# A change to a kernel

A Trainium2 kernel in raw Bass. Each change is traced through the code before it is run; then its result is given, and at the end why.

## The inputs

From the reference program:

~~~python
D_MODEL = 2048
BATCH = 1
SEQ = 256
DEPTH = 1
MIX_WIDTH = D_MODEL
ATTN_WIDTH = MIX_WIDTH // 2
CONV_WIDTH = MIX_WIDTH - ATTN_WIDTH
N_HEADS = 8
HEAD_DIM = ATTN_WIDTH // N_HEADS
QK_DIM = HEAD_DIM // 2
CONV_K = 3
D_FF = ((8 * D_MODEL + 3 * 256 - 1) // (3 * 256)) * 256
N_BUCKETS = 32
MAX_DISTANCE = 128
Q_BLOCK = 128
NORM_EPS = 1e-6
SUBLN_EPS = 1e-5
IN_COLS = 3 * ATTN_WIDTH + 3 * CONV_WIDTH
N_META = 16
HEAD_DIM_2 = 64
RWKV_HEADS = 16
RWKV_WIDTH = RWKV_HEADS * HEAD_DIM_2
FOX_HEADS = 16
FOX_WIDTH = FOX_HEADS * HEAD_DIM_2
DECAY_LORA = 96
AAA_LORA = 96
GATE_LORA = 256
D_FF_2 = -(-8 * D_MODEL // (3 * 256)) * 256
RMS_EPS = 1e-6
GN_EPS = 64e-5
ATTN_SCALE = HEAD_DIM_2 ** -0.5
RWKV_SPLITS = (RWKV_WIDTH, 2 * RWKV_WIDTH, 3 * RWKV_WIDTH,
               3 * RWKV_WIDTH + DECAY_LORA, 3 * RWKV_WIDTH + DECAY_LORA + AAA_LORA)
RWKV_COLS = 3 * RWKV_WIDTH + DECAY_LORA + AAA_LORA + GATE_LORA
FOX_SPLITS = (FOX_WIDTH, 2 * FOX_WIDTH, 3 * FOX_WIDTH)
def setup_inputs(seed=0):
    out = dict(first_inputs(seed))
    for name, value in second_inputs(seed + 1).items():
        if name != "x":
            out[name + "_2"] = value
    return out
def setup_inputs(seed=0):
    import zlib
    import numpy as np
    out = dict(_drawn_inputs(seed))
    spreads = {}
    factors = {'lambda_q1': 3.548,
     'lambda_q2': 56.63,
     'norm1_g_2': 2.999,
     'rwkv_w2_2': 8.0,
     'rwkv_a0_2': 7.363,
     'rwkv_k_k_2': 64.0,
     'rwkv_k_a_2': 5.288,
     'rwkv_gn_w_2': 30.381,
     'rwkv_gn_b_2': 64.0,
     'fox_q_norm_g_2': 8.0,
     'fox_k_norm_g_2': 8.0,
     'norm2_g_2': 8.0}
    for name, (base, spread) in spreads.items():
        noise = np.random.default_rng([zlib.crc32(name.encode()), seed]).standard_normal(out[name].shape)
        drawn = base * np.exp(spread * noise) if base else spread * noise
        out[name] = __import__('jax').numpy.asarray(drawn.astype(out[name].dtype))
    for name, factor in factors.items():
        out[name] = (out[name] * factor).astype(out[name].dtype)
    return out
~~~

## The kernel

This version passes the check below. Parts that the changes do not touch are left out, as marked.

~~~python
import itertools
import math
from contextlib import ExitStack
import numpy as np
import concourse.bass as bass
from concourse import mybir
P = 128
D = 2048
SEQ = 256
META = 16
TOK = META + SEQ
KT = D // P
FF = 5632
FT = FF // P
HEADS = 8
# ... lines 16 to 18 left out
BUCKETS = 32
MAX_DIST = 128
CT = 1024 // P
LANES = 16
RHD = 64
# ... lines 24 to 34 left out
MASKED = -1e30
# ... lines 36 to 44 left out
def constants():
    p = np.arange(P)
    parts = {}
# ... lines 48 to 60 left out
    parts["ident_blocks"] = i == j
    parts["room"] = np.zeros((P, 640))
    parts["chunk_starts"] = np.ones((P, META + 2 * P + 3))
    parts["chunk_starts"][:, [0, META + 1, META + P + 2]] = 0
    k = np.arange(TOK)[None, :]
    parts["fox_mask"] = np.where(k <= P + META + p[:, None], 0.0, MASKED)
    sel = np.zeros((P, 46))
    sel[:64, 14], sel[64:, 15] = 1, 1
    parts["half_to_row"] = sel
    sel = np.zeros((P, 15))
# ... lines 71 to 77 stand in the diff
    nf = np.maximum(n, exact).astype(np.float32)
    large = exact + (np.log(nf / np.float32(exact)) / np.float32(math.log(MAX_DIST / exact))
                     * np.float32(BUCKETS - exact)).astype(np.int32)
    bucket = np.where(n < exact, n, np.minimum(large, BUCKETS - 1))
    hot = np.zeros((P, dist.size))
    hot[bucket, np.arange(dist.size)] = 1
    parts["bucket_hot"] = hot
    parts["line_mask"] = np.tile(np.where(dist >= 0, 0.0, MASKED), (P, 1))
# ... lines 86 to 92 left out
class Order:
    def __init__(self, sem, steps):
        self.sem, self.steps, self.next = sem, {s: n + 1 for n, s in enumerate(steps)}, 0
        assert len(self.steps) == len(steps)
    def did(self, step):
        self.next += 1
        assert self.steps[step] == self.next, (step, self.steps[step], self.next)
        return self.sem, 1
    def after(self, step):
        return self.sem, self.steps[step]
# ... lines 103 to 109 left out
        self.u1 = first_unit + iters * len(units)
        self.t1 = first_tile + iters * tiles_per_iter
def transformer_pair_kernel(nc, a, out, table_at):
    ctx = ExitStack()
    with ctx:
        sb = lambda name, shape, dt=F32: ctx.enter_context(nc.sbuf_tensor(name, shape, dt))
        sem = lambda name: ctx.enter_context(nc.semaphore(name))
# ... lines 117 to 121 left out
        res = sb("res", [P, KT, TOK])
        n_tab = max(e for n, (b, e) in table_at.items() if n not in ("bucket_hot", "line_mask"))
        tab = sb("tab", [P, n_tab])
        T = {n: tab[:, b:e] for n, (b, e) in table_at.items() if e <= n_tab}
        vec = sb("vec", [P, 2, P])
        rstd = sb("rstd", [P, TOK])
        inv = sb("inv", [P, TOK])
        ones = sb("ones", [P, P])
        lam = sb("lam", [P, 8])
# ... lines 131 to 139 stand in the diff
        tables_in = itertools.count()
        arena = sb("arena", [P, ARENA])
        psum = ctx.enter_context(nc.psum_tensor("psum", [P, 8, 512], F32))
        def area(at, *shape):
# ... lines 144 to 146 left out
                v = v.rearrange("p (a b) -> p a b", b=shape[1])
            elif len(shape) == 3:
                v = v.rearrange("p (a b c) -> p a b c", b=shape[1], c=shape[2])
            return v
# ... lines 151 to 167 stand in the diff
        def va(col):
            return vec[:, 0, col:col + 1]
        def vb(col):
            return vec[:, 1, col:col + 1]
        X = slice(META, TOK)
# ... lines 173 to 181 left out
        def rows(w, col):
# ... lines 183 to 202 left out
            ("fox", 24, tiles_of(w_in2, [FOX0 + P * n for n in range(24)]), 1),
# ... lines 204 to 209 left out
        L, u, t, d, n_side = {}, 0, 0, 0, 0
# ... lines 211 to 229 left out
        unit_used = sem("unit_used")
# ... lines 231 to 262 left out
        def unit_hi(lin, i, s, halves=range(2)):
# ... lines 264 to 268 left out
            wait(nc.scalar, unit_used, u - 1)
# ... lines 270 to 748 left out
        class Post(GroupNorm):
# ... lines 750 to 753 left out
            def rows(self, g, b):
# ... lines 755 to 956 left out
        def start_sp_late():
# ... lines 958 to 962 left out
            for n, name in enumerate(("lambda_q1", "lambda_k1", "lambda_q2", "lambda_k2")):
                sp.dma_start(lam_in[:, n, :], a[name].broadcast_to([P, QK])).then_inc(s_lam, 16)
        lines = area(3 * D + 800 + 256 + 8, HEADS, SEQ + P - 1)
        def start_pe_x(g):
# ... lines 967 to 981 left out
            if g == 0:
                pe.wait_ge(s_rows[0], 16 * ROWS0)
                pe.transpose(psum[:, 0, 0:P], rows_in[:, 0], ident).then_inc(*start_pe.did("vec0"))
        def start_pe_vec1():
# ... lines 986 to 989 left out
            pe.transpose(psum[:, 6, 0:P], rows_in[:, 1], ident).then_inc(*start_pe.did("vec1"))
        def start_pe_lines(n):
# ... lines 992 to 995 left out
            for h in (2 * n, 2 * n + 1):
                if h >= 2:
                    pe.wait_ge(*start_dve.after(("line", h - 2)))
                pe.matmul(psum[:, 6 + h % 2, 0:SEQ + P], bias_r[:, h:h + 1].broadcast_to([2 * BUCKETS, P]),
                          hot_r, start=True, stop=True) \
# ... lines 1001 to 1037 left out
        def start_dve_vec1():
# ... lines 1039 to 1050 left out
            for n in range(2):
                rows = slice(n * BUCKETS, (n + 1) * BUCKETS)
                v.tensor_copy(hot_r[rows, 0:SEQ + P - 1], line_tab[0:BUCKETS, 0])
                v.tensor_copy(hot_r[rows, SEQ + P - 1:SEQ + P], line_tab[0:BUCKETS, 0, 0:1])
            v.tensor_copy(bias_r[0:BUCKETS, :], bias_in[0:BUCKETS, :]).then_inc(*start_dve.did("bias_hi"))
# ... lines 1056 to 1059 left out
        def start_dve_lines(n):
# ... lines 1061 to 1065 left out
            if n == 1:
                v.wait_ge(*start_act.after("exp_lambda"))
                v.scalar_tensor_tensor(out=lam[:, 4:5], in0=lam[:, 2:3], scalar=LAMBDA_INIT,
                                       in1=lam[:, 3:4], op0=ALU.add, op1=ALU.subtract) \
# ... lines 1070 to 1073 left out
        bias = area(14336, 2, SEQ)
        s_buf = area(14848, 2, 768)
        e_buf = area(16384, 2, 768)
        wt_buf = area(17920, 2, 384)
# ... lines 1078 to 1084 stand in the diff
            at_act_steps += [("exp", i)] * (i < H)
            if i < H:
                at_dve_steps += [(n, i) for n in ("s0", "s", "max0", "max", "neg",
                                                  "rsum", "rlam", "t0", "t", "w0", "w")]
        conv_steps = lambda *tiles: [(f"conv{t}", j) for j in tiles for t in (1, 2)]
# ... lines 1090 to 1096 stand in the diff
        at_pe = Order(sem("attn_pe"), at_pe_steps)
        at_act = Order(sem("attn_act"), at_act_steps)
        at_dve = Order(sem("attn_dve"), at_dve_steps)
        conv_z = sem("conv_z")
        mx, sums, rs = small[:, 0:8], small[:, 8:16], small[:, 16:24]
        rows_sm = small2[0:H, 0:SEQ]
        CONV_DST = [gc_t, hc_t, gb_t]
        n_side_conv = L["conv"].iters
        def mixer_pe(side):
            pe = nc.tensor
            pe.wait_ge(*start_dve.after(("line", H - 1)))
            side(4)
            pe.wait_ge(proj_done, L["w_in"].iters)
            for n in range(4):
# ... lines 1111 to 1113 left out
                mm.then_inc(*at_pe.did(("v", n)))
            side(2)
            for i in range(H + 2):
                if i < H:
                    if i < 2:
                        pe.wait_ge(*at_act.after(("v", 2 * i + 1)))
# ... lines 1120 to 1128 left out
                    mm.then_inc(*at_pe.did(("scores", i)))
                if i >= 2:
                    h = i - 2
                    pe.wait_ge(*at_act.after(("wt", h)))
                    if h >= 1:
                        pe.wait_ge(*at_act.after(("osq", h - 1)))
# ... lines 1135 to 1138 left out
                    pe.matmul(o[:, P:SEQ], v_tok[:, 1, hc], ws[:, SEQ:SEQ + P], start=False,
                              stop=True, skip_group_check=True).then_inc(*at_pe.did(("o", h)))
                if 1 <= i <= H:
# ... lines 1142 to 1144 left out
                    wt = psum[:, 4]
                    pe.transpose(wt[:, 0:P], w[:, 0:P], ident)
                    pe.transpose(wt[:, P:2 * P], w[:, P:2 * P], ident)
                    pe.transpose(wt[:, 2 * P:3 * P], w[:, 2 * P:3 * P], ident) \
                        .then_inc(*at_pe.did(("wt", h)))
                side({0: 12, H - 1: 14, H: 6, H + 1: 4}.get(i, 18))
            pe.wait_ge(*at_act.after(("osq", H - 1)))
            for h in range(H):
                mm = pe.matmul(psum[0:H, 1, 0:SEQ], T["tile_to_row"][:, 7 - h:15 - h], k_t[:, h],
# ... lines 1154 to 1165 stand in the diff
        def mixer_conv_sum():
            pe = nc.tensor
            for j in (0, 2, 4, 6, 7):
                if j < 6:
                    pe.wait_ge(*at_dve.after(("qsum", j // 2)))
                else:
                    pe.wait_ge(*at_act.after(("csq", 3)))
                mm = pe.matmul(psum[:, 5, 0:SEQ], ones[:, :], gc_t[:, j], start=j == 0, stop=j == CT - 1)
            mm.then_inc(*at_pe.did("csum"))
        def mixer_act(side):
            s = nc.scalar
            side(4)
            for n in range(4):
                s.wait_ge(*at_pe.after(("v", n)))
                s.activation(v_tok[:, n // 2, (n % 2) * 512:(n % 2 + 1) * 512], psum[:, n, :],
                             ACT.Copy).then_inc(*at_act.did(("v", n)))
            side(2)
            for i in range(H + 2):
                if i >= 2:
                    h = i - 2
                    s.wait_ge(*at_pe.after(("o", h)))
                    s.activation(q_t[:, h], psum[:, 5, 0:SEQ], ACT.Copy) \
                        .then_inc(*at_act.did(("o", h)))
                    s.activation(k_t[:, h], psum[:, 5, 0:SEQ], ACT.Square) \
                        .then_inc(*at_act.did(("osq", h)))
                if 1 <= i <= H:
                    h = i - 1
                    s.wait_ge(*at_pe.after(("wt", h)))
                    s.activation(wt_buf[:, h % 2], psum[:, 4, 0:384], ACT.Copy) \
                        .then_inc(*at_act.did(("wt", h)))
                if i < H:
# ... lines 1197 to 1207 left out
                    mm.then_inc(*at_act.did(("exp", i)))
                side({0: 7, H - 1: 9, H: 6, H + 1: 4}.get(i, 13))
            table(ACT.Sqrt)
            for j in range(CT):
                s.wait_ge(conv_z, j + 1)
                s.activation(gc_t[:, j], hc_t[:, j], ACT.Copy, scale=va(W_CONV + 2 * CT + j)) \
# ... lines 1214 to 1220 stand in the diff
                s.activation(gc_t[:, 2 * n:2 * n + 2], gb_t[:, 2 * n:2 * n + 2], ACT.Square) \
                    .then_inc(*at_act.did(("csq", n)))
            def c_hi(j):
# ... lines 1224 to 1236 left out
            s.activation(rstd[:, X], inv[:, X], ACT.Sqrt).then_inc(*at_act.did("crstd"))
            for j in range(4):
                c_hi(j)
            unit_hi(L["w_out"], 0, 2)
            for j in range(4, CT):
# ... lines 1242 to 1247 stand in the diff
                    v.wait_ge(*at_pe.after(("scores", i)))
                    v.wait_ge(bias_loaded[i % 2], 16 * (i // 2 + 1))
                    if i >= 2:
                        v.wait_ge(*at_pe.after(("wt", i - 2)))
# ... lines 1252 to 1274 left out
                    v.wait_ge(*at_act.after(("exp", i)))
# ... lines 1276 to 1295 left out
            def conv(*tiles):
                for j in tiles:
                    v.wait_ge(*at_act.after(("y", j)))
# ... lines 1299 to 1312 left out
            v.wait_ge(*at_pe.after("osum"))
            v.tensor_scalar(rows_sm, psum[0:H, 1, 0:SEQ], 1.0 / HD, SUBLN_EPS, ALU.mult, ALU.add) \
                .then_inc(*at_dve.did("ovar"))
# ... lines 1316 to 1321 stand in the diff
                v.scalar_tensor_tensor(out=v_t[:, j], in0=q_t[:, j], scalar=lam[:, 5:6],
                                       in1=psum[:, 2 + j % 4, 0:SEQ], op0=ALU.mult,
                                       op1=ALU.mult).then_inc(*at_dve.did(("a", j)))
# ... lines 1325 to 1333 left out
            def square_sum(n):
                v.wait_ge(*at_act.after(("csq", n)))
# ... lines 1336 to 1349 left out
            v.wait_ge(*at_pe.after("csum"))
# ... lines 1351 to 1354 left out
            v.wait_ge(*at_act.after("crstd"))
# ... lines 1356 to 1374 left out
        def part_lo_n(name, src, k, nth):
            nc.vector.wait_ge(act_hi_ready, ACT_BASE[name] + nth + 1)
            nc.vector.tensor_tensor(act_lo[:, k, X], src, act_hi[:, k, X].bitcast(F32),
                                    ALU.subtract).then_inc(act_lo_ready, 1)
        def mixer_pool():
            g = nc.gpsimd
            g.wait_ge(*start_dve.after(("line", HEADS - 1)))
# ... lines 1382 to 1405 left out
        PIECES = [slice(0, META), slice(META, META + P), slice(META + P, TOK)]
# ... lines 1407 to 1446 left out
        state, state_h = place(RHD), place(2, RHD)
# ... lines 1448 to 1452 left out
        rows_kk = small2[0:LANES]
        def zt(n):
            return z[:, n, 1:ZP]
        lora_w = (LORA, LORA, P, P)
# ... lines 1457 to 1463 stand in the diff
        INV_ACT = ["raw0", "p2", "r1t", "s8", "v16", "s16", "v32", "s32", "x64", "v128", "x128"]
        rw_dve_steps += [(n, 0) for n in ("ld", "mid", "run")]
        for j in range(8):
            rw_dve_steps += [(n, j) for n in ("a", "t1", "kf", "kkn", "rk")] + [("yc", j - 1)] * (j > 0)
            rw_dve_steps += [(n, j) for n in ["b", "bh", "kh", "ah", "rh", "bv"] + INV_DVE
                             + ["u1", "sd", "s1", "sh2", "x2", "u2"]]
            rw_dve_steps += [(n, j + 1) for n in ("ld", "mid") if j < 7] + [("ys", j)]
            rw_dve_steps += [("run", j + 1)] if j < 7 else [("yc", 7)]
        rw_dve_steps += ["yvar", "yinv", "ylo"]
# ... lines 1473 to 1489 left out
        rd, ra, rp = (Order(sem(n), s) for n, s in (("rwkv_dve", rw_dve_steps), ("rwkv_act", rw_act_steps),
# ... lines 1491 to 1506 left out
        def rwkv_pool():
            g = nc.gpsimd
            w2, a2, g2, w0 = a["rwkv_w2_2"][0], a["rwkv_a2_2"][0], a["rwkv_g2_2"][0], a["rwkv_w0_2"]
            def slices(j):
                b, c = j % 2, slice(j * P, (j + 1) * P)
                if j >= 2:
                    g.wait_ge(*rp.after(("logits", j - 2)))
# ... lines 1514 to 1516 left out
            def gate_slices(j):
                b, c = j % 4, slice(j * P, (j + 1) * P)
                if j >= 4:
                    g.wait_ge(*rp.after(("out", j - 4)))
                elif j >= 2:
                    g.wait_ge(*rp.after(("logits", 7)))
# ... lines 1523 to 1531 left out
            for t in range(24):
# ... lines 1533 to 1535 left out
                g.wait_ge(acc_free, L["fox"].t0 + t + 1)
# ... lines 1537 to 1552 left out
        def rwkv_pe(side):
            pe = nc.tensor
            for j in range(8):
# ... lines 1556 to 1559 left out
                if j == 7:
                    mm.then_inc(*rp.did("kksum"))
                else:
                    mm.then_inc(kk_used, 1)
            def front(j):
                b = j % 2
                pe.wait_ge(loaded_w2[b], 48 * (j // 2 + 1))
                if j == 0:
                    pe.wait_ge(*ra.after("tanh"))
                    pe.wait_ge(*rd.after("kkvar"))
                    pe.wait_ge(*rd.after(("z", 25)))
                pe.matmul(psum[:, 0, 0:TOK], w2s[0:LORA + 1, b], tw[0:LORA + 1, :], start=True, stop=True)
                pe.matmul(psum[:, 1, 0:TOK], a2s[0:LORA, b], z[0:LORA, 25, 1:ZP], start=True, stop=True) \
                    .then_inc(*rp.did(("logits", j)))
                if j == 0:
# ... lines 1575 to 1581 stand in the diff
                pe.wait_ge(*rd.after(("rk", j)))
                pe.matmul(psum[:, 0, 0:TOK], T["head_sum"], diff[:, 0], start=True, stop=True) \
                    .then_inc(*rp.did(("bonus", j)))
                side(3)
                pe.wait_ge(*rd.after(("kh", j)))
                c1 = PIECES[1]
                for n, src in enumerate((bh[:, c1], kh[:, c1], zt(16 + j)[:, c1], zt(16 + j)[:, PIECES[2]])):
                    pe.transpose(psum[:, 1, n * P:(n + 1) * P], src, ident)
                hs = [slice(h * RHD, (h + 1) * RHD) for h in range(2)]
# ... lines 1591 to 1594 left out
                mm.then_inc(*rp.did(("toks", j)))
# ... lines 1596 to 1608 left out
                mm.then_inc(*rp.did(("blocks", j)))
                def gram(n, c):
# ... lines 1611 to 1620 left out
                    if c:
                        mm.then_inc(*rp.did((f"gram{n}", j)))
                side(7)
                def product(bank, l, r_, step, nq=5):
# ... lines 1625 to 1628 left out
                    mm.then_inc(*rp.did((step, j)))
# ... lines 1630 to 1660 left out
                mm.then_inc(*rp.did(("v64", j)))
                pe.matmul(psum[:, 0, 2 * RHD:3 * RHD], gm0.rearrange("p n t -> p (n t)"), tokm[:, 2],
                          start=True, stop=True).then_inc(*rp.did(("x0", j)))
# ... lines 1664 to 1669 left out
                mm.then_inc(*rp.did(("x64t", j)))
# ... lines 1671 to 1674 left out
                mm.then_inc(*rp.did(("x64", j)))
# ... lines 1676 to 1678 left out
                mm.then_inc(*rp.did(("u0", j)))
# ... lines 1680 to 1683 left out
                for h in heads:
# ... lines 1685 to 1688 left out
                    mm.then_inc(*rp.did((("v128", h), j)))
# ... lines 1690 to 1694 left out
                mm.then_inc(*rp.did(("s0", j)))
                side(1)
                def chunk_x(c):
# ... lines 1698 to 1700 left out
                    pe.matmul(psum[:, 0, 0:P], ar[:, 0, PIECES[c + 1]], state_h.rearrange("p h v -> p (h v)"),
                              start=False, stop=True, skip_group_check=True) \
                        .then_inc(*rp.did((f"x{c + 1}", j)))
                for h in heads:
# ... lines 1705 to 1712 left out
                    mm.then_inc(*rp.did((("x128", h), j)))
                for c in range(2):
# ... lines 1715 to 1724 left out
                    mm.then_inc(*rp.did((f"u{c + 1}", j)))
# ... lines 1726 to 1745 left out
                    mm.then_inc(*rp.did(("y1s1" if c == 0 else "y2", j)))
# ... lines 1747 to 1750 left out
                pe.matmul(psum[:, 3, 0:SEQ], T["head_center"], ys, start=True, stop=True) \
                    .then_inc(*rp.did(("yc", j)))
            side(8)
            pe.wait_ge(*ra.after("ysq"))
            for j in range(8):
                mm = pe.matmul(psum[0:LANES, 0, 0:SEQ], T["half_to_row"][:, 14 - 2 * j:30 - 2 * j],
                               y_sq[:, j], start=j == 0, stop=j == 7)
            mm.then_inc(*rp.did("ysum"))
            side(8)
            pe.wait_ge(*rd.after("ylo"))
            for j in range(8):
                b, g2 = j % 2, gate_w[j % 4]
                pe.wait_ge(loaded_g2[j % 4], 16 * (j // 4 + 1))
# ... lines 1764 to 1770 stand in the diff
                side(2)
        kk_used = sem("kk_used")
        shifts = (shift, a_t, kf)
# ... lines 1774 to 1776 left out
        def shifted(n):
            rows = rows_of(n)
# ... lines 1779 to 1786 left out
        def lerp(n):
            v, rows = nc.vector, rows_of(n)
# ... lines 1789 to 1809 left out
        def rwkv_act(side):
# ... lines 1811 to 1831 left out
            s.wait_ge(*rd.after("kkinv"))
            root_hi(rows_kk, TOK).then_inc(*ra.did("kkr"))
            pick_lanes(0).then_inc(*ra.did(("pick", 0)))
            table(ACT.Tanh)
            for j in range(8):
# ... lines 1837 to 1856 left out
                if j < 7:
                    s.wait_ge(*rp.after(("kkspread", j)))
                    pick_lanes(j + 1).then_inc(*ra.did(("pick", j + 1)))
# ... lines 1860 to 1919 left out
            root_hi(rows_kk[:, 0:SEQ], SEQ).then_inc(*ra.did("yr"))
            for j in range(8):
                if j > 0:
                    s.wait_ge(*rp.after(("out", j - 1)))
                pick_lanes(j).then_inc(*ra.did(("ypick", j)))
                side(2)
        def rwkv_dve(side):
# ... lines 1927 to 1935 left out
            v.memset(inv64, 0.0)
            v.tensor_scalar(half_a0[:, :], vec[:, 1, V_A0:V_A0 + 8], 0.5, None, ALU.mult)
            for n in range(24, 28):
# ... lines 1939 to 1945 stand in the diff
            v.wait_ge(*rd.after("kkvar"))
            v.reciprocal(rows_kk, rows_kk).then_inc(*rd.did("kkinv"))
            v.wait_ge(*ra.after("kkr"))
            root_lo(rows_kk, TOK).then_inc(*rd.did("kklo"))
# ... lines 1950 to 1961 left out
            def centered(j):
                v.wait_ge(*rp.after(("yc", j)))
# ... lines 1964 to 1967 left out
            for j in range(8):
# ... lines 1969 to 1975 left out
                v.tensor_scalar(kf, a_t, 1.0, vb(V_KA + j), ALU.subtract, ALU.mult).then_inc(*D_("t1"))
# ... lines 1977 to 1979 left out
                v.wait_ge(*rp.after(("kkspread", j)))
# ... lines 1981 to 1999 left out
                v.wait_ge(*rp.after(("toks", j)))
# ... lines 2001 to 2012 left out
                v.wait_ge(*rd.after("gm_zero"))
# ... lines 2014 to 2055 left out
                v.tensor_copy(xs[0:PAIR, 0], psum[0:PAIR, 0, 2 * RHD:3 * RHD]).then_inc(*D_("x0"))
# ... lines 2057 to 2061 left out
                v.tensor_copy(us[0:PAIR, 0], psum[0:PAIR, 0, 3 * RHD:4 * RHD]).then_inc(*D_("u0"))
# ... lines 2063 to 2112 left out
            v.wait_ge(*rp.after("ysum"))
# ... lines 2114 to 2119 left out
            root_lo(rows_y, SEQ).then_inc(*rd.did("ylo"))
            side(8)
            for j in range(8):
                yj = zt(j)[:, META:TOK]
                v.wait_ge(*rp.after(("out", j)))
# ... lines 2125 to 2142 left out
        vtm, lft, c_tok = place(P), place(3, LANES), place(2, LANES)
# ... lines 2144 to 2148 left out
        c_neg = small2[64:64 + LANES]
        C_ROW = (RHD, 0)
        qn = [inv[:, 0:SEQ], tab[:, table_at["head_sum"][0]:table_at["head_center"][1]]]
        kn = [scan_tab[:, 768:768 + TOK], sum_sq]
        c_rows = sem("c_rows")
# ... lines 2154 to 2167 stand in the diff
            fp_steps += [(n, j - 1) for n in (("wt", "v", "o") if j == 8 else ("wt", "o")) if j]
        fd, fa, fp = (Order(sem(n), s) for n, s in (("fox_dve", fd_steps), ("fox_act", fa_steps),
                                                    ("fox_pe", fp_steps)))
        rows_qk = small2[0:32 + LANES]
        qk_rows = (slice(0, LANES), slice(32, 32 + LANES))
        def fox_dve_f():
            v = nc.vector
            v.tensor_tensor(flk[fr], psum[fr, 4, 0:TOK], rstd[fr, :], ALU.mult).then_inc(*fd.did("f1"))
            v.wait_ge(fox_bias_loaded, 16)
            v.wait_ge(*fd.after("f1"))
            v.tensor_scalar(flk[fr], flk[fr], f_bias[fr, 0:1], None, ALU.add).then_inc(*fd.did("f2"))
        def fox_dve_abs():
            v = nc.vector
            v.wait_ge(*fd.after("f2"))
            v.tensor_scalar(fl2[fr], flk[fr], 0.0, None, ALU.min).then_inc(*fd.did("fmin"))
            v.wait_ge(*fd.after("fmin"))
            v.scalar_tensor_tensor(out=fl2[fr], in0=fl2[fr], scalar=-2.0, in1=flk[fr], op0=ALU.mult,
                                   op1=ALU.add).then_inc(*fd.did("fabs"))
        def fox_dve_log():
            v = nc.vector
            v.wait_ge(*fa.after("fln"))
            v.scalar_tensor_tensor(out=flk[fr], in0=flk[fr], scalar=0.0, in1=fl2[fr], op0=ALU.min,
                                   op1=ALU.subtract).then_inc(*fd.did("flog"))
        def fox_dve(side):
# ... lines 2192 to 2194 left out
            v.wait_ge(*fp.after("lft"))
            v.tensor_copy(lft[0:META, 0:1], psum[0:META, 1, 0:LANES].unsqueeze(1))
            v.tensor_copy(lft[:, 1:3], psum[:, 1, LANES:3 * LANES].rearrange("p (a b) -> p a b", a=2)) \
                .then_inc(*fd.did("lft"))
            side(8)
            v.wait_ge(*fp.after("ctok"))
            v.tensor_scalar(c_neg, psum[0:LANES, 2, 0:TOK], -1.0, None, ALU.mult) \
# ... lines 2202 to 2207 stand in the diff
            v.wait_ge(*fd.after("qkvar"))
            v.reciprocal(rows_qk, rows_qk).then_inc(*fd.did("qkinv"))
            for t, h in ((qn[0], 1), (kn[0], 1), (qn[1], 0), (kn[1], 0)):
                ins = v.memset(t[h * RHD:(h + 1) * RHD], 0.0)
            ins.then_inc(*fd.did("zeros"))
            v.wait_ge(*fd.after("zeros"))
            v.memset(qn[0][C_ROW[0]:C_ROW[0] + 1], 1.0)
# ... lines 2215 to 2221 stand in the diff
                    v.wait_ge(*fp.after(("spread", j)))
                    hs = [slice(h * RHD, (h + 1) * RHD) for h in range(2)]
                    for h, r in enumerate(hs):
# ... lines 2225 to 2227 left out
                    for h, r in enumerate(hs):
# ... lines 2229 to 2232 left out
                if j > 0:
                    fs, fsum, frs = (t[(j - 1) % 2] for t in (fs_s, per(fsum_s), per(frs_s)))
                    v.wait_ge(*fa.after(("exp", j - 1)))
                    v.reciprocal(frs, fsum).then_inc(*fd.did(("rs", j - 1)))
                    v.wait_ge(*fd.after(("rs", j - 1)))
# ... lines 2238 to 2241 left out
                    ins.then_inc(*fd.did(("w", j - 1)))
# ... lines 2243 to 2252 left out
                v.wait_ge(*fp.after(("scores", j)))
                if j >= 2:
                    v.wait_ge(*fp.after(("wt", j - 2)))
# ... lines 2256 to 2264 left out
                v.wait_ge(*fd.after(("s21", j)))
                v.tensor_reduce(fmx[:, 0::2], fs[:, :, 0:N1], AX, ALU.max).then_inc(*D_("max1"))
                v.tensor_reduce(fmx[:, 1::2], fs[:, :, N1:], AX, ALU.max).then_inc(*D_("max2"))
                v.wait_ge(*fd.after(("max2", j)))
# ... lines 2269 to 2272 left out
        def fox_pool():
            g = nc.gpsimd
            g.wait_ge(*fd.after("ones"))
            for j in range(8):
                if j:
                    g.wait_ge(*fp.after(("scores", j - 1)))
# ... lines 2279 to 2281 left out
        def fox_act_f():
            s = nc.scalar
            s.wait_ge(*fd.after("fabs"))
            s.activation(fl2[fr], fl2[fr], ACT.Exp, scale=-1.0).then_inc(*fa.did("fexp"))
            s.wait_ge(*fa.after("fexp"))
            s.activation(fl2[fr], fl2[fr], ACT.Ln, bias=1.0).then_inc(*fa.did("fln"))
        def fox_act(side):
            s = nc.scalar
            s.wait_ge(*rd.after(("y3", 7)))
            s.wait_ge(fox_loaded, 48)
            s.activation(fsq[0], fq, ACT.Square).then_inc(*fa.did("qsq"))
# ... lines 2293 to 2300 stand in the diff
                for h in range(2):
                    for b, part in enumerate((fs[:, h, 0:N1], fs[:, h, N1:])):
                        n = 2 * h + b
                        ins = s.activation(part, part, ACT.Exp, bias=fmx[:, n:n + 1],
                                           accum_out=fsum[:, n:n + 1])
                ins.then_inc(*fa.did(("exp", j)))
            def values(j):
                s.wait_ge(*fp.after(("v", j)))
                s.activation(vt.rearrange("p a b -> p (a b)"), psum[:, 2, 0:2 * P], ACT.Copy)
                s.activation(vtm[0:META], psum[0:META, 2, 2 * P:3 * P], ACT.Copy) \
                    .then_inc(*fa.did(("v", j)))
            def weights(j):
                s.wait_ge(*fp.after(("wt", j)))
                s.activation(fwt, psum[:, 0:2, 0:384], ACT.Copy)
                s.activation(fwm[0:META], psum[0:META, 3, :].rearrange("p (h t) -> p h t", h=2),
                             ACT.Copy).then_inc(*fa.did(("wt", j)))
            def outs(j):
                s.wait_ge(*fp.after(("o", j)))
# ... lines 2319 to 2324 stand in the diff
                    if j == 7:
                        exps(7)
                    weights(j - 1)
# ... lines 2328 to 2347 left out
            for k in range(8, KT):
                if k == KT - 1:
                    s.wait_ge(*fa.after(("o", 7)))
                part_hi("branch", y_src(k), k, X)
        def fox_pe(side):
            pe = nc.tensor
            pe.wait_ge(*fd.after("flog"))
            for n, t in enumerate(PIECES):
                rows = t.stop - t.start
                mm = pe.transpose(psum[0:rows, 1, n * LANES:(n + 1) * LANES], flk[fr, t],
                                  ident[fr, 32:32 + LANES])
            mm.then_inc(*fp.did("lft"))
            side(4)
            pe.wait_ge(*fd.after("lft"))
            tri = T["gram_mask"][:, P:2 * P]
            for n, t in enumerate(PIECES):
                for b in range(n + 1):
                    rows = PIECES[b].stop - PIECES[b].start
# ... lines 2366 to 2370 left out
            mm.then_inc(*fp.did("ctok"))
            side(4)
            pe.wait_ge(*fa.after("ksq"))
            for j in range(8):
                for n, rows in enumerate((slice(0, 32), qk_rows[1])):
                    at = 14 - 2 * j
                    mm = pe.matmul(psum[rows, 0, 0:TOK],
                                   T["half_to_row"][:, at:at + rows.stop - rows.start],
# ... lines 2379 to 2385 stand in the diff
                for n in (1, 2):
                    pe.transpose(psum[:, 2, (n - 1) * P:n * P], fv[:, j, PIECES[n]], ident)
                pe.transpose(psum[0:META, 2, 2 * P:3 * P], fv[:, j, PIECES[0]], ident) \
# ... lines 2389 to 2401 stand in the diff
                    side(3)
                if j < 8:
                    pe.wait_ge(*fd.after(("kn1", j)))
                    pe.wait_ge(c_rows, 32 * (j + 1))
                    for h in range(2):
                        for c, (o, n) in enumerate(((0, N1), (N1, N2))):
                            mm = pe.matmul(psum[:, 4 + h, o:o + n], qn[h][:, c * P:(c + 1) * P],
                                           kn[h][:, 0:n], start=True, stop=True)
                    mm.then_inc(*fp.did(("scores", j)))
# ... lines 2411 to 2414 left out
                pe.wait_ge(*fd.after(("w", j - 1)))
# ... lines 2416 to 2423 left out
                mm.then_inc(*fp.did(("wt", j - 1)))
                if j == 8:
                    values(7)
                    side(4)
                    pe.wait_ge(*fa.after(("v", 7)))
                else:
                    side(3)
                pe.wait_ge(*fa.after(("wt", j - 1)))
# ... lines 2432 to 2441 left out
                mm.then_inc(*fp.did(("o", j - 1)))
# ... lines 2443 to 2447 left out
            pe.wait_ge(*fa.after(("o", 7)))
# ... lines 2449 to 2465 left out
        def gates_evac(t):
# ... lines 2467 to 2470 left out
            if t == 10:
                v.wait_ge(*rp.after(("logits", 7)))
            if t == 18:
                v.wait_ge(*fp.after("qksum"))
            v.tensor_tensor(gate_tiles[t], psum[:, SIDE_BANK + t % 2:SIDE_BANK + t % 2 + 1, 0:SEQ],
                            rstd[:, X].unsqueeze(1), ALU.mult).then_inc(acc_free, 1)
# ... lines 2477 to 2777 left out
~~~

## The check

Each version is built for the chip and then run in the instruction-level simulator with its race detector on. The run must end, and the outputs must be finite and agree with the reference within bounds. A version can fail by a data race, a semaphore race, a deadlock, NaN or inf, wrong values, a read of memory that it has not written, or a refusal by the build. The simulator fills memory that was never written with NaN and refuses most reads of bytes that still belong to an earlier tile. The race detector takes semaphore waits and drains, with what follows from them, as order. Queue order serves between TensorE's matmuls and transposes, except in the row-tile case below; on another engine it does not order a compute instruction's write after an earlier compute instruction's read, whatever the distance. It also counts as data races, when nothing orders them, two engines on one PSUM bank and 32-partition quadrant, reads included; two matmuls from different row tiles of one tiling mode into one bank and quadrant; and two Pool instructions in which different Q7 cores both read or both write the same 16 partitions, the cores being counted from each operand's start partition. A wait on an engine's compute instruction covers its earlier compute instructions. Most reads of SBUF or PSUM bytes last written under another tensor's name are refused, padding included.

## Change 1, to the kernel above

~~~diff
--- before.py
+++ after.py
@@ -71,7 +71,7 @@
     sel[:, 7] = 1
     parts["tile_to_row"] = sel
     c = np.arange(LANES)[None, :]
-    parts["lanes"] = (p[:, None] == c) | (p[:, None] == 32 + c)
+    parts["lanes"] = p[:, None] % 32 == c
     dist = 255 - np.arange(SEQ + P - 1)
     n = np.maximum(dist, 0)
     exact = BUCKETS // 2
@@ -131,9 +131,10 @@
         lam_in = sb("lam_in", [P, 4, QK])
         small = sb("small", [P, 64])
         small2 = sb("small2", [96, TOK])
-        spread = sb("spread", [2 * BUCKETS, TOK + P], F32R)
-        root, pick = spread[0:48, 0:TOK], spread[0:48, TOK:]
-        hot_r, bias_r = spread[:, 0:SEQ + P], spread[:, SEQ + P:SEQ + P + HEADS]
+        spread = sb("spread", [P, TOK + P], F32R)
+        root, pick, lanes = spread[:, 0:TOK], spread[:, TOK:], spread[:, TOK:TOK + LANES]
+        root_k = act.rearrange("p a k t -> p (a k) t")[:, 0:TOK // META, 0:META]
+        hot_r, bias_r = spread[0:2 * BUCKETS, 0:SEQ + P], spread[0:2 * BUCKETS, SEQ + P:SEQ + P + HEADS]
         half_a0 = sb("half_a0", [P, 8])
         f_bias = sb("f_bias", [P, 1])
         unused = sb("unused", [P, 16])
@@ -151,17 +152,17 @@
         line_dram = nc.dram_tensor("bias_lines", [HEADS, P, SEQ + P], F32, kind="Internal").ap()
         ident = T["ident"]
         def pick_lanes(j):
-            return nc.scalar.activation(pick[:, :].rearrange("p (h n) -> p h n", h=2),
-                                        T["lanes"][0:48, 2 * j:2 * j + 2].unsqueeze(2).broadcast_to([48, 2, RHD]),
+            return nc.scalar.activation(pick.rearrange("p (h n) -> p h n", h=2),
+                                        T["lanes"][:, 2 * j:2 * j + 2].unsqueeze(2).broadcast_to([P, 2, RHD]),
                                         ACT.Copy)
-        def root_hi(rows, n):
-            nc.scalar.activation(root[0:LANES, 0:n], rows, ACT.Sqrt)
+        def root_hi(rows, n, count=LANES):
+            nc.scalar.activation(root[0:count, 0:n], rows, ACT.Sqrt)
             return nc.scalar.activation(rows, rows, ACT.Sqrt)
-        def root_lo(rows, n):
-            return nc.vector.tensor_tensor(root[32:32 + LANES, 0:n], rows, root[0:LANES, 0:n].bitcast(F32),
+        def root_lo(rows, n, count=LANES):
+            return nc.vector.tensor_tensor(root[64:64 + count, 0:n], rows, root[0:count, 0:n].bitcast(F32),
                                            ALU.subtract)
-        def root_spread(out, n):
-            return nc.tensor.matmul(out, pick[:, :], root[:, 0:n], start=True, stop=True)
+        def root_spread(out, moving):
+            return nc.tensor.matmul(out, pick, moving, start=True, stop=True)
         G_PRE, G_POST, G_FPRE, G_FPOST, G_CONV, W_CONV, G_SUBLN = 0, 16, 32, 48, 64, 72, 96
         (G_N1, G_N2, V_A0, V_KK, V_KA, V_RK, V_GNW, V_GNB, MU_RKV, MU_W, MU_A, MU_G, G_FQ,
          G_FK) = 0, 16, 32, 40, 48, 56, 64, 72, 80, 104, 105, 106, 108, 109
@@ -1078,7 +1079,7 @@
         H = HEADS
         at_pe_steps = [("v", n) for n in range(4)]
         at_act_steps = [("v", n) for n in range(4)]
-        at_dve_steps = []
+        at_dve_steps = ["root0"]
         for i in range(H + 2):
             at_pe_steps += [("scores", i)] * (i < H) + [("o", i - 2)] * (i >= 2) + [("wt", i - 1)] * (1 <= i <= H)
             at_act_steps += [("o", i - 2), ("osq", i - 2)] * (i >= 2) + [("wt", i - 1)] * (1 <= i <= H)
@@ -1090,7 +1091,7 @@
         at_pe_steps += ["osum"] + [("spread", h) for h in range(H)] + ["csum"]
         at_act_steps += [("y", j) for j in range(CT)] + ["orstd"] \
             + [("csq", n) for n in range(CT // 2)] + ["crstd"]
-        at_dve_steps += conv_steps(0, 1, 2) + ["ovar", "oinv"] + conv_steps(3) \
+        at_dve_steps += conv_steps(0, 1, 2) + ["ovar", "oinv", "olo"] + conv_steps(3) \
             + [("a", j) for j in range(CT)] + [("gc", 0), ("gc", 1)] + conv_steps(4, 5, 6, 7) \
             + [("gc", 2)] + [("qsum", n) for n in range(3)] + [("gc", 3), "cvar", "cinv"] \
             + [("c", j) for j in range(CT)]
@@ -1154,12 +1155,12 @@
                                start=h == 0, stop=h == H - 1)
             mm.then_inc(*at_pe.did("osum"))
             side(8)
-            pe.wait_ge(*at_act.after("orstd"))
+            pe.wait_ge(*at_dve.after("olo"))
             for h in range(H):
                 if h >= 4:
                     pe.wait_ge(*at_dve.after(("a", h - 4)))
-                pe.matmul(psum[:, 2 + h % 4, 0:SEQ], ident[0:H, h:h + 1].broadcast_to([H, P]),
-                          rows_sm, start=True, stop=True).then_inc(*at_pe.did(("spread", h)))
+                pe.matmul(psum[:, 2 + h % 4, 0:SEQ], lanes[:, h:h + 1].broadcast_to([P, P]),
+                          root[:, 0:SEQ], start=True, stop=True).then_inc(*at_pe.did(("spread", h)))
                 if h == 3:
                     side(4)
             side()
@@ -1214,7 +1215,7 @@
                     .then_inc(*at_act.did(("y", j)))
             side(8)
             s.wait_ge(*at_dve.after("oinv"))
-            s.activation(rows_sm, rows_sm, ACT.Sqrt).then_inc(*at_act.did("orstd"))
+            root_hi(rows_sm, SEQ, H).then_inc(*at_act.did("orstd"))
             side()
             def csq(n):
                 s.wait_ge(*at_dve.after(("gc", n)))
@@ -1242,6 +1243,8 @@
                 c_hi(j)
         def mixer_dve(side):
             v = nc.vector
+            v.memset(root.bitcast(F32), 0.0)
+            v.tensor_copy(lanes, T["lanes"]).then_inc(*at_dve.did("root0"))
             side(6)
             for i in range(H + 1):
                 if i < H:
@@ -1316,6 +1319,8 @@
             v.wait_ge(*at_dve.after("ovar"))
             v.reciprocal(rows_sm, rows_sm).then_inc(*at_dve.did("oinv"))
             side(8)
+            v.wait_ge(*at_act.after("orstd"))
+            root_lo(rows_sm, SEQ, H).then_inc(*at_dve.did("olo"))
             conv(3)
             for j in range(CT):
                 v.wait_ge(*at_pe.after(("spread", j)))
@@ -1457,7 +1462,7 @@
         loaded_w2 = [sem("lora_slices0"), sem("lora_slices1")]
         fox_bias_loaded = sem("fox_bias_loaded")
         rw_dve_steps = ["zero", "om"] + [("z", n) for n in range(24)] + ["ones_row"]
-        rw_dve_steps += [("z", n) for n in range(24, 28)] + ["gm_zero", "root0", "kkvar", "kkinv", "kklo"]
+        rw_dve_steps += [("z", n) for n in range(24, 28)] + ["gm_zero", "kkvar", "kkinv", "kklo"]
         heads = range(2)
         INV_DVE = ["raw1", "n8", "n8t", "i8t", "ip2", "p2t", "nm", "nm_diag", "ip4", "gm0", "s8t", "s16t",
                    "gram", "s32t", "v64", "x0", "x64t", "u0", "v128", "s0", "sh1", "x128", "x1"]
@@ -1575,7 +1580,7 @@
                     side(4)
                     pe.wait_ge(*rd.after("kklo"))
                 pe.wait_ge(*ra.after(("pick", j)))
-                root_spread(psum[:, 2, 0:TOK], TOK).then_inc(*rp.did(("kkspread", j)))
+                root_spread(psum[:, 2, 0:TOK], root).then_inc(*rp.did(("kkspread", j)))
             front(0)
             for j in range(8):
                 side(4)
@@ -1764,7 +1769,7 @@
                 if j >= 2:
                     pe.wait_ge(*rd.after(("y3", j - 2)))
                 pe.wait_ge(*ra.after(("ypick", j)))
-                root_spread(psum[:, 2 + b, 0:SEQ], SEQ)
+                root_spread(psum[:, 2 + b, 0:SEQ], root[:, 0:SEQ])
                 pe.matmul(psum[:, 4 + b, 0:SEQ], g2[:, 0:P], sg[:, 0], start=True, stop=False)
                 pe.matmul(psum[:, 4 + b, 0:SEQ], g2[:, P:2 * P], sg[:, 1], start=False, stop=True) \
                     .then_inc(*rp.did(("out", j)))
@@ -1939,7 +1944,6 @@
                 lerp(n)
             v.memset(gm, 0.0).then_inc(*rd.did("gm_zero"))
             side(16)
-            v.memset(root[:, :].bitcast(F32), 0.0).then_inc(*rd.did("root0"))
             v.wait_ge(*rp.after("kksum"))
             v.tensor_scalar(rows_kk, psum[0:LANES, 0, 0:TOK], 1e-24, None, ALU.max) \
                 .then_inc(*rd.did("kkvar"))
@@ -2154,14 +2158,14 @@
         vt = lam_in[:, :, :].rearrange("p a b -> p (a b)").rearrange("p (a b) -> p a b", a=2)
         N1, N2 = META + P, TOK
         fr = slice(32, 32 + LANES)
-        fd_steps = ["f1", "f2", "fmin", "fabs", "flog", "lft", "cneg", "ctok", "qkvar", "qkinv",
-                    "zeros", "ones", "gq"]
-        fa_steps = ["fexp", "fln", "qsq", "ksq", "qkr"]
+        fd_steps = ["f1", "f2", "fmin", "fabs", "flog", "lft", "cneg", "ctok", "root0", "qkvar", "qkinv",
+                    "zeros", "ones", "gq", "qklo"]
+        fa_steps = ["fexp", "fln", "qsq", "ksq", "qkr"] + [("pick", 0)]
         fp_steps = ["lft", "ctok", "qksum"]
         for j in range(9):
             fd_steps += [(n, j) for n in ("qn0", "qn1", "kn0", "kn1") if j < 8] + [(n, j - 1) for n in ("rs", "w") if j]
             fd_steps += [(n, j) for n in ("s10", "s20", "s11", "s21", "max1", "max2", "neg") if j < 8]
-            fa_steps += [(n, j - 1) for n in (("wt", "v") if j == 8 else ("v",)) if j]
+            fa_steps += [("pick", j + 1)] * (j < 7) + [(n, j - 1) for n in (("wt", "v") if j == 8 else ("v",)) if j]
             fa_steps += [("exp", 7)] * (j == 7) + [("wt", j - 1)] * (0 < j < 8) + [("o", j - 1)] * (j > 0)
             fa_steps += [("exp", j)] * (j < 7)
             fp_steps += [("spread", j)] * (j < 8) + [("v", j - 1)] * (0 < j < 8) + [("scores", j)] * (j < 8)
@@ -2202,6 +2206,8 @@
                 .then_inc(*fd.did("cneg"))
             v.tensor_copy(c_tok, psum[:, 3, 0:2 * LANES].rearrange("p (a b) -> p a b", a=2)) \
                 .then_inc(*fd.did("ctok"))
+            v.wait_ge(unit_used, L["fox"].u1)
+            v.memset(root_k.bitcast(F32), 0.0).then_inc(*fd.did("root0"))
             v.wait_ge(*fp.after("qksum"))
             v.tensor_scalar(rows_qk, psum[0:32 + LANES, 0, 0:TOK], 1.0 / RHD, RMS_EPS, ALU.mult, ALU.add) \
                 .then_inc(*fd.did("qkvar"))
@@ -2215,7 +2221,12 @@
             v.memset(qn[1][C_ROW[1]:C_ROW[1] + 1], 1.0).then_inc(*fd.did("ones"))
             v.tensor_scalar(lam[:, 6:7], vb(G_FQ), RHD ** -0.5, None, ALU.mult).then_inc(*fd.did("gq"))
             v.wait_ge(*fd.after("gq"))
-            side(8)
+            side(6)
+            v.wait_ge(*fa.after("qkr"))
+            v.tensor_tensor(root[64:64 + LANES], rows_qk[qk_rows[0]], root[0:LANES].bitcast(F32), ALU.subtract)
+            v.tensor_tensor(root_k[96:96 + LANES], rows_qk[qk_rows[1]].rearrange("p (a t) -> p a t", t=META),
+                            root_k[qk_rows[1]].bitcast(F32), ALU.subtract).then_inc(*fd.did("qklo"))
+            side(2)
             for j in range(9):
                 D_ = lambda n: fd.did((n, j))
                 if j < 8:
@@ -2293,8 +2304,11 @@
             s.activation(fsq[1], fk, ACT.Square).then_inc(*fa.did("ksq"))
             side(16)
             s.wait_ge(*fd.after("qkinv"))
+            s.activation(root[0:LANES], rows_qk[qk_rows[0]], ACT.Sqrt)
+            s.activation(root_k[qk_rows[1]], rows_qk[qk_rows[1]].rearrange("p (a t) -> p a t", t=META), ACT.Sqrt)
             s.activation(rows_qk, rows_qk, ACT.Sqrt).then_inc(*fa.did("qkr"))
             table(ACT.Exp)
+            pick_lanes(0).then_inc(*fa.did(("pick", 0)))
             def exps(j):
                 fs, fmx, fsum = fs_s[j % 2], fmx_s[:, j % 2], fsum_s[:, j % 2]
                 s.wait_ge(*fd.after(("neg", j)))
@@ -2319,6 +2333,9 @@
                 s.activation(fq[:, j, X], psum[:, 2, 0:SEQ], ACT.Copy).then_inc(*fa.did(("o", j)))
             for j in range(8):
                 side(4)
+                if j < 7:
+                    s.wait_ge(*fp.after(("spread", j)))
+                    pick_lanes(j + 1).then_inc(*fa.did(("pick", j + 1)))
                 if j > 0:
                     values(j - 1)
                     side(8)
@@ -2379,7 +2396,7 @@
                                    fsq[n][:, j], start=j == 0, stop=j == 7, skip_group_check=True)
             mm.then_inc(*fp.did("qksum"))
             side(8)
-            pe.wait_ge(*fa.after("qkr"))
+            pe.wait_ge(*fd.after("qklo"))
             def values(j):
                 if j > 0:
                     pe.wait_ge(*fa.after(("o", j - 1)))
@@ -2389,13 +2406,10 @@
                     .then_inc(*fp.did(("v", j)))
             for j in range(9):
                 if j < 8:
-                    for n, rows in enumerate(qk_rows):
-                        for h in range(2):
-                            lane = rows.start + 2 * j + h
-                            mm = pe.matmul(psum[h * RHD:(h + 1) * RHD, n, 0:TOK],
-                                           ident[rows, lane:lane + 1].broadcast_to([LANES, RHD]),
-                                           rows_qk[rows], start=True, stop=True)
-                    mm.then_inc(*fp.did(("spread", j)))
+                    pe.wait_ge(*fa.after(("pick", j)))
+                    root_spread(psum[:, 0, X], root[:, X])
+                    root_spread(psum[:, 1, 0:TOK].rearrange("p (a t) -> p a t", t=META), root_k) \
+                        .then_inc(*fp.did(("spread", j)))
                     side(4)
                 if 0 < j < 8:
                     values(j - 1)
~~~

### Trace

1. The hunks, in order.
- `lanes` table: ones where `p % 32 == c`.
- `spread` grows to `[P, TOK + P]`; `root` is columns 0:272, `pick` 272:400, `lanes` 272:288; `root_k` is a view of `act`.
- `root_hi`, `root_lo`, `root_spread`: 128 partitions, low part at partition 64, argument `count`.
- Step lists: `root0` and `olo` in `at_dve`; `root0` leaves `rd`; `root0`, `qklo` in `fd`; `pick` in `fa`.
- `mixer_pe`: the spread waits on `olo`, reads `lanes` and `root`.
- `mixer_act`: `root_hi(rows_sm, SEQ, H)`.
- `mixer_dve`: memset of `root`, copy into `lanes`, `root_lo`.
- `rwkv_pe`: new argument form. `rwkv_dve`: memset removed.
- `fox_dve`: memset of `root_k`, two subtracts. `fox_act`: two Sqrt writes, `pick_lanes`.
- `fox_pe`: waits on `qklo` and `pick`; two `root_spread` into banks 0 and 1.

2. Space. The free size of `spread` stays 400 words; SBUF does not grow.

3. Step orders. `at_dve`: `root0` first, then `oinv`, `olo`, `conv(3)`, as coded. `fd`: `ctok`, `root0`, `qkvar`, and `gq`, `qklo`, as coded. `fa`: `qkr`, `("pick", 0)`, then at j=0 `("pick", 1)`; at j=6 `("pick", 7)` precedes `("v", 5)`; j=7 has no pick. The asserts in `Order.did` hold.

4. Is the mixer memset ordered after TensorE's reads of `hot_r` (columns 0:384) and `bias_r` (384:392)? The memset covers 0:272 and `lanes` 272:288, both inside `hot_r`. The matmuls of `start_pe_lines` read `hot_r` for h = 0..7. VectorE's steps `("line", h)` read those results from banks 6 and 7, and `mixer_pe` waits `start_dve.after(("line", H - 1))`. The VectorE wait on matmul 7 and the call order stand in lines left out. If `mixer_dve` follows `("line", 7)` on the queue, that wait covers all eight matmuls. VectorE's own earlier accesses to those columns are writes, which the matmuls already waited for. The printed lines show no open pair.

5. Does ScalarE's `root[0:8, 0:256]` write follow the memset? It waits `oinv`, a later VectorE step than `root0`, and a wait covers earlier instructions. `root_lo` waits `orstd`, incremented by the second Sqrt, which covers the first. TensorE waits `olo`. Column h of `lanes` has ones at h, 32+h, 64+h, 96+h. The sum is hi (row h) + 0 + lo (row 64+h) + 0, so the value is right. The inputs of `root_lo` both start at partition 0, the output at 64.

6. RWKV without its memset. Rows 16:64 and 80:128 stay zero from the mixer. Rows 0:16 and 64:80 are written over 0:272 by `root_hi(rows_kk, TOK)` and `root_lo`. Are these writes ordered after the mixer's reads of `root` and `lanes`? ScalarE waits `kkinv`, which follows VectorE's wait on `kksum`, a later TensorE instruction than the mixer spreads. `pick_lanes(0)` overwrites `lanes` behind the same wait. In the y phase columns 256:272 keep kk values, and only `root[:, 0:SEQ]` is read.

7. Fox q path. `root[0:16]` is rewritten after ScalarE waits `rd.after(("y3", 7))`. VectorE waited `("out", 7)` for that step, and this covers the last RWKV `root_spread` and its read of `pick`. Row 64:80 is written after `qkr`. `psum[:, 0, X]` receives columns 16:272; the earlier code filled 0:272. The q consumers stand in lines left out; `qn` is SEQ wide, which matches X. Columns 0:16 of bank 0 were written on partitions 0:48 by `qksum`.

8. Fox k path, shape. `root_k` is `[128, 17, 16]`, 17 × 16 = 272, and the output is rearranged with t=16 to match. It needs 17 rows of `(a k)`; with `act_hi` and `act_lo` of KT=16 rows each there are 32. It takes columns 0:16, the meta columns. Hi lies in rows 32:48, lo in 96:112, the rest is zero from the memset; `pick` selects lane, 32+lane, 64+lane, 96+lane. Both inputs of the second subtract start at partition 32. The first subtract starts both at 0, so neither has inputs in different quadrants. The Trainium skill, page "PSUM — Partial Sum Buffer", limits one matmul output to 512 columns; 272 fits.

9. Is the memset of `root_k` ordered after the readers of `act[..., 0:16]`? It waits `unit_used` to `L["fox"].u1`, the end of the fox linear's units. The last sixteen of those units read `act` over all tokens. Which engine increments `unit_used` is left out; the name and the ScalarE wait `unit_used, u - 1` point to TensorE. The side tiles drained in `gates_evac` write `0:SEQ`, so their matmuls are 256 wide; their operand lines are left out. `part_hi("branch", ..., X)` and `part_lo_n` write only X, disjoint from 0:16. Could the wait deadlock? The fox outputs `fq`, `fk` are loaded under `fox_loaded` before `qsq`, and `qksum` waits `ksq`, so TensorE finishes the fox linear before the step VectorE waits on next. Its position relative to `ctok` on VectorE's `side` work is not printed.

10. ScalarE's write of `root_k[32:48]` waits `qkinv`, which comes after `root0` on VectorE. VectorE's write at 96:112 follows its own memset, with a wait on `qkr` in between that chains through `qkinv`. The in-place Sqrt of `rows_qk` follows two ScalarE reads of the same bytes with no wait. Queue order does not order a write after an earlier read off TensorE. Is this a race? All three activations read `rows_qk`, and the third writes it. `root_hi` has the same pair: `activation(root[...], rows, Sqrt)` then `activation(rows, rows, Sqrt)`, with no wait.

11. That pair needs resolving against the rule, not by likeness alone. The rule as worded would flag `root_hi`, which runs in the passing RWKV phase over `rows_kk`. The detector therefore accepted a read followed by an in-place read-and-write on ScalarE of identical bytes. The new mixer pair is the same call. The fox case differs only in two partial reads (0:16, 32:48) of the 48 rows written. The Trainium skill does not say how the detector separates these cases. The suspicion stays a possibility, lowered by a recorded acceptance.

12. The pick handshake. `pick_lanes(j + 1)` waits `("spread", j)`, incremented by the second matmul, which covers both reads of `pick`. TensorE waits `("pick", j)`. For j=0: spread 0 needs `qklo` and pick 0; `qklo` needs `qkr`. VectorE runs `side(6)` before that wait and ScalarE `side(16)` before `qkr`; TensorE's `side(8)` precedes its wait on `qklo`. The split 6+2 keeps the total of 8; the side contents are left out. At j=7, pick 7 was issued in ScalarE's trip 6 after spread 6. ScalarE's `exps(j - 1)` precedes it and needs scores j−1, which TensorE issues before spread j.

13. Removed waits. `orstd` and `qkr` on TensorE are now reached through `olo` and `qklo`. The removed fox matmuls carried no waits; banks 0 and 1 keep their earlier guards.

14. Weighing. No printed line gives a certain fault. Possible ones, in rank: the in-place Sqrt of step 10, the mixer memset over `hot_r`, a deadlock through the moved side split. The riskiest new access is the memset of `root_k` inside `act`, closed by `v.wait_ge(unit_used, L["fox"].u1)`. The forecast is a pass.

Verdict before the run: it passes the check (chance of passing: 66 in 100).

### Result

The version failed with a data race.

~~~text
RaceCondition: Single-core race (core 0)
WRITE(small2) without proper synchronization with prior op READ(small2) which is Activation instruction #1198, but this WRITE is only synchronized with Activation instructions through #1192.
Prior Instruction I-16900 : ACT Activation out=[dt.float32r@act_set+278528:[[8704, 16], [272, 17], [1, 16]]] in=[dt.float32@small2_set+8704:[[272, 16], [1, 272]], 0, 1, 0] func=ActivationFunctionType.Sqrt 
Current Instruction I-16901 : ACT Activation out=[dt.float32@small2_set:[[272, 48], [1, 272]]] in=[dt.float32@small2_set:[[272, 48], [1, 272]], 0, 1, 0] func=ActivationFunctionType.Sqrt  update:S[fox_act]++1
~~~

## Trying a fix

Step 10 found it: #1198 (I-16900) reads `small2` rows 32:48, and I-16901 overwrites rows 0:48, synchronized only through #1192. This repair orders both reads before `qkr`. One step on the second read covers both; `root_hi`, accepted on identical bytes, stays.

~~~diff
--- before.py
+++ after.py
@@ -2161,5 +2161,5 @@
         fd_steps = ["f1", "f2", "fmin", "fabs", "flog", "lft", "cneg", "ctok", "root0", "qkvar", "qkinv",
                     "zeros", "ones", "gq", "qklo"]
-        fa_steps = ["fexp", "fln", "qsq", "ksq", "qkr"] + [("pick", 0)]
+        fa_steps = ["fexp", "fln", "qsq", "ksq", "qkhi", "qkr"] + [("pick", 0)]
         fp_steps = ["lft", "ctok", "qksum"]
         for j in range(9):
@@ -2306,5 +2306,7 @@
             s.wait_ge(*fd.after("qkinv"))
             s.activation(root[0:LANES], rows_qk[qk_rows[0]], ACT.Sqrt)
-            s.activation(root_k[qk_rows[1]], rows_qk[qk_rows[1]].rearrange("p (a t) -> p a t", t=META), ACT.Sqrt)
+            s.activation(root_k[qk_rows[1]], rows_qk[qk_rows[1]].rearrange("p (a t) -> p a t", t=META), ACT.Sqrt) \
+                .then_inc(*fa.did("qkhi"))
+            s.wait_ge(*fa.after("qkhi"))
             s.activation(rows_qk, rows_qk, ACT.Sqrt).then_inc(*fa.did("qkr"))
             table(ACT.Exp)
~~~

The wait for `qkhi` completes the `root_k` Sqrt and, as an earlier ScalarE instruction, the `root` Sqrt, so both reads precede the write. The step stands between `ksq` and `qkr` in list and code, and later counts shift through `Order`. It waits on nothing but ScalarE's own work, so no deadlock arises. What remains is a fault hidden later in the fox phase, such as a left-out reader of bank 0 or of the meta columns in `act`. Chance of passing: 84 in 100.

The patched version passed the check.

The run confirms that completing the reads before the in-place write clears the reported race; the patched version was not run on a chip. The patch cures the fault and keeps the whole change. It gives up only the back-to-back issue of the `root_k` Sqrt and the write. No run tested the read of rows 0:16 alone. `root_hi` still writes `rows` after an unwaited read; a wait could be added there too.

## Why change 1 failed

The check states the rule: off TensorE, queue order does not order a write after an earlier read. Before the change the printed lines have no ScalarE read of `rows_qk` between the wait on `qkinv` and this write, and that version passed. `root_hi` passes without a wait where read and write share one access pattern. The Trainium skill, page "PSUM — Partial Sum Buffer", calls the ScalarE queue strict FIFO; no run settles harm on a chip.

The trace in hindsight. Step 10 named the pair. Step 11 let it go: "The fox case differs only in two partial reads (0:16, 32:48) of the 48 rows written", and it lowered the suspicion "by a recorded acceptance". That assumed that the acceptance of `root_hi`, where the read operand and the written operand are the same `rows`, carries over to reads of parts of `rows_qk`. With that difference, no wait between the lines, and the rule quoted in step 10, nothing closed the pair. Step 14 ranked it first among the possible faults, then named the `root_k` memset as the riskiest access and forecast a pass; "No printed line gives a certain fault" was false. The other suspicions, the memset over `hot_r` and the `side` split, stand unchanged in the patched version, which passed.

To carry over. When a change puts a read before a write of the same bytes on one engine other than TensorE, at whatever distance, look for the wait that orders the two. Where a passing pair without a wait is taken as evidence, compare the access patterns of read and write in both pairs, start partition and extent. A passing pair with identical patterns does not clear a pair whose patterns differ.
